# A change to a kernel

A Trainium2 kernel in raw Bass. Each change is traced through the code before it is run; then its result is given, and at the end why.

## The inputs

From the reference program:

~~~python
D_MODEL = 1024
BATCH = 1
SEQ = 256
DEPTH = 1
ATTN_HEADS = 8
HEAD_DIM = 64
ATTN_WIDTH = ATTN_HEADS * HEAD_DIM
IDX_HEADS = 8
IDX_DIM = 32
MAX_TOPK_KEYS = 256
Q_BLOCK = 64
SSD_HEADS = 8
SSD_HEAD_DIM = 64
SSD_WIDTH = SSD_HEADS * SSD_HEAD_DIM
SSD_GROUPS = 2
D_STATE = 128
CONV_WIDTH = 4
CHUNK = 128
MIX_WIDTH = ATTN_WIDTH + SSD_WIDTH
PEER_HEADS = 8
N_KEYS = 128
N_EXPERTS = N_KEYS * N_KEYS
PEER_QUERY_DIM = 256
PEER_HALF = PEER_QUERY_DIM // 2
PEER_SUB_TOPK = 16
PEER_TOPK = 16
TOK_BLOCK = 128
ROPE_THETA = 10000.0
LN_EPS = 1e-5
DEEPNORM_ALPHA = (2 * DEPTH) ** 0.25
DEEPNORM_BETA = (8 * DEPTH) ** -0.25
IN_SIZES = (ATTN_WIDTH, ATTN_WIDTH, ATTN_WIDTH, IDX_HEADS * IDX_DIM, IDX_DIM, IDX_HEADS,
            SSD_WIDTH, SSD_WIDTH + 2 * SSD_GROUPS * D_STATE, SSD_HEADS)
IN_WIDTH = sum(IN_SIZES)
SPLIT_POINTS = tuple(sum(IN_SIZES[:i + 1]) for i in range(len(IN_SIZES) - 1))
XBC_WIDTH = SSD_WIDTH + 2 * SSD_GROUPS * D_STATE
~~~

The reference program's inputs, by name, type and shape:

~~~text
x: float32 [1, 256, 1024]
positions: int32 [1, 256]
w_in: float32 [1, 1024, 3376]
conv_w: float32 [1, 4, 1024]
conv_b: float32 [1, 1024]
dt_bias: float32 [1, 8]
a_log: float32 [1, 8]
d_skip: float32 [1, 8]
ssm_norm_w: float32 [1, 512]
w_out: float32 [1, 1024, 1024]
ln1_g: float32 [1, 1024]
ln1_b: float32 [1, 1024]
peer_wq: float32 [1, 1024, 2048]
peer_k1: float32 [1, 128, 128]
peer_k2: float32 [1, 128, 128]
peer_u: float32 [1, 16384, 1024]
peer_v: float32 [1, 16384, 1024]
ln2_g: float32 [1, 1024]
ln2_b: float32 [1, 1024]
~~~

## The kernel

This version passes the check below. Parts that the changes do not touch are left out, as marked.

~~~python
from contextlib import ExitStack
import concourse.bass as bass
import numpy as np
from concourse import mybir
P = 128
D_MODEL, SEQ = 1024, 256
TILES = SEQ // P
KT = D_MODEL // P
HEADS, HEAD_DIM = 8, 64
ATTN_WIDTH = HEADS * HEAD_DIM
IDX_HEADS, IDX_DIM = 8, 32
TOPK_KEYS = min(256, SEQ // 4)
# ... lines 13 to 16 left out
CT = XBC_WIDTH // P
# ... lines 18 to 21 left out
PEER_HEADS, N_KEYS, PEER_TOPK = 8, 128, 16
SIDES = 2 * PEER_HEADS
UNITS = TILES * PEER_HEADS
SLOTS = PEER_TOPK
ROPE_THETA, LN_EPS = 10000.0, 1e-5
ALPHA = 2.0 ** 0.25
TWO_PI = 2.0 * np.pi
# ... lines 29 to 35 left out
PSUM_BANKS = 8
IDX_PARTS = [range(0, 1), range(1, 2), range(2, 4), range(4, 6), range(6, 8)]
WARM_MATMULS = 5
LAST_APART = 3
# ... lines 40 to 76 left out
def build_layer(nc, x, x_columns, positions, row_vectors, w_idx, w_q, w_in, ssm_norm_w,
# ... lines 78 to 82 left out
    EARLY_UNITS = len(early) // SLOTS
    LOOP_FIRST, LOOP_TURNS = PEER_HEADS + 1, 3
    assert LOOP_FIRST + 2 * LOOP_TURNS == UNITS - 1
    LN2_UNIT = 5
    LATE_QUERIES = {4 * 2 + 1 + n: (n % 2, 4 + n // 2) for n in range(2 * (PEER_HEADS - 4))}
    turn = early[-SLOTS:]
    assert len(early) == EARLY_UNITS * SLOTS and sorted(turn) == list(range(SLOTS))
    ctx = ExitStack()
    with ctx:
        def sb(name, words, dtype=f32):
            return ctx.enter_context(nc.sbuf_tensor(name, [P, words], dtype))
        def sem(name):
            return ctx.enter_context(nc.semaphore(name))
        CHUNK, SLOT = KT * 512, 2 * D_MODEL
        arena = sb("arena", SLOTS * SLOT)
        SCRATCH = 0
        def view(tensor, at, *dims):
            size = int(np.prod(dims))
            flat = tensor[:, at:at + size]
# ... lines 102 to 106 left out
        def chunk(position, columns=512):
            return view(arena, position * CHUNK, KT, columns)
        logits = view(arena, SCRATCH, HEADS, SEQ)
        RAW_LEN = SEQ + CONV_WIDTH - 1
        xbc_raw = view(arena, SCRATCH + 2048, CT, RAW_LEN)
        rope_a = view(arena, SCRATCH + 2048, 512)
        rope_b = view(arena, SCRATCH + 2560, 512)
        at = SCRATCH + 2048 + CT * RAW_LEN
        decay = view(arena, at, SSD_HEADS, P)
        turns = view(arena, at, 2 * TILES * HALF_FREQS)
        cum_rows = view(arena, at + 1024, P)
        idx_nat = view(arena, at + 640, TILES, 3 * P)
        xdt = view(arena, at + 1536, SSD_HEADS, 64)
        xdt_end = view(arena, at + 2048, SSD_HEADS, 64)
        state_t = view(arena, at + 2560, SSD_WIDTH)
        y_ssd = view(arena, at + 3072, SSD_HEADS, 64)
        b_nat = view(arena, at + 3584, GROUPS, P)
        freqs = view(arena, at + 3840, HALF_FREQS)
        assert at + 3840 + HALF_FREQS <= SCRATCH + 2 * CHUNK
        x_rows = sb("x_sb", TILES * D_MODEL)
        x_sb = view(x_rows, 0, TILES, D_MODEL)
# ... lines 128 to 145 left out
        probs_t = [view(mid, 2048, 1, HEADS, P), view(arena, SCRATCH, TILES, HEADS, P)]
# ... lines 147 to 149 left out
        ln_rows = sb("ln_gb", 2 * D_MODEL)
        ln_gb = view(ln_rows, 0, 2, D_MODEL)
# ... lines 152 to 174 left out
        stats, moments, rstd = sb("stats", 12), sb("moments", 2), sb("rstd", 1)
# ... lines 176 to 185 left out
        last_rows = ctx.enter_context(nc.sbuf_tensor("last_rows", [P, LAST_APART, 2], i32))
        alpha_ident = upper
        gate_e, gate_sum = sb("gate_e", 16), sb("gate_sum", 1)
        gate = ctx.enter_context(nc.sbuf_tensor("gate", [P, 2, 16], f32))
        dots = ctx.enter_context(nc.sbuf_tensor("dots", [P, 2, 16], f32))
        gelu = ctx.enter_context(nc.sbuf_tensor("gelu", [P, 2, 16], f32))
        weight = ctx.enter_context(nc.sbuf_tensor("weight", [P, 2, 16], f32))
        banks = [ctx.enter_context(nc.psum_tensor(f"bank{n}", [P, 512], f32)) for n in range(PSUM_BANKS)]
# ... lines 194 to 222 left out
        rows_in = [sem(f"rows_in{j}") for j in range(SLOTS)]
# ... lines 224 to 226 left out
        dots_ready, gelu_ready, weight_ready, diag_ready = (sem(n) for n in ("dots_ready", "gelu_ready", "weight_ready", "diag_ready"))
        slot_used, scaled_ready, sum_added = (sem(n) for n in ("slot_used", "scaled_ready", "sum_added"))
        sum_copied, half_back = ([sem(f"{n}{half}") for half in range(2)] for n in ("sum_copied", "half_back"))
        SUM_BACK = 6
        last_rows_ready, alpha_ready = sem("last_rows_ready"), sem("alpha_ready")
        last_values_in = [sem(f"last_values_in{n}") for n in range(LAST_APART)]
        result_ready, out_stored = sem("result_ready"), sem("out_stored")
        def bank(job):
            return banks[job_bank[job]]
# ... lines 236 to 246 left out
        def step_rows(source, some, columns):
            rows = source[some[0] * P * columns:(some[-1] + 1) * P * columns]
# ... lines 249 to 256 left out
        def head_weights(h):
# ... lines 258 to 263 left out
            return [view(wq_homes, 2 * KT * P, KT // 2, 2 * P), view(arena, 3 * SLOT, KT // 2, 2 * P)]
# ... lines 265 to 284 left out
        def slots_of(u):
            return early[u * SLOTS:(u + 1) * SLOTS] if isinstance(u, int) and u < EARLY_UNITS else turn
        def fills(u, j):
            slot = slots_of(u)[j]
            if isinstance(u, int) and u < EARLY_UNITS:
                return early[:u * SLOTS + j + 1].count(slot)
            return u - EARLY_UNITS + 1 + early.count(slot)
        def slot_groups(u):
            sizes = (4, 4, 4, 4)
            if isinstance(u, int):
                if u < 2:
                    sizes = (2,) * 8
                elif u == UNITS - 1:
                    sizes = (2,) * 4 + (1,) * 8
            ends = np.cumsum(sizes).tolist()
            return [range(end - size, end) for size, end in zip(sizes, ends)]
        def groups_done(u, g):
            if isinstance(u, int) and u < 2:
                return 8 * u + g + 1
            return 4 * u + 8 + g + 1
# ... lines 305 to 309 left out
        def _(sp):
            def load_chunk(name, source, first):
                sp.dma_start(chunk(places[name]), source[:, :, first:first + 512]).then_inc(w_in_sem[name], 16)
# ... lines 313 to 332 left out
            sp.dma_start(x_sb, x.rearrange("(t p) n -> p t n", p=P)).then_inc(x_in, 16)
            for place, source in ((norm_w[:, :], ssm_norm_w), (ln_gb[:, 0, :], ln1_g), (ln_gb[:, 1, :], ln1_b)):
                sp.dma_start(place, cast_rows(source)).then_inc(ln1_in, 16)
# ... lines 336 to 346 left out
            load_head(1)
            wait_job(sp, ("T_y", 1))
            load_part(3, 1)
            for h in range(4, PEER_HEADS):
                wait_job(sp, ("peer_q", 1, h - 4))
                load_head(h)
            sp.wait_ge(y_ready, TILES)
            for n, source in enumerate((ln2_g, ln2_b)):
                sp.dma_start(ln2_rows[2 * n:2 * n + 2, :], source.rearrange("(a b) -> a b", a=2)).then_inc(ln2_in, 16)
            for t in range(TILES):
                for half in range(2):
                    part = slice(half * 512, (half + 1) * 512)
                    sp.wait_ge(result_ready, 2 * t + half + 1)
                    sp.dma_start(out[t * P:(t + 1) * P, part], x_sb[:, t, part]).then_inc(out_stored, 16)
            sp.wait_ge(out_stored, 2 * 16 * TILES)
        @block.gpsimd
        def _(pool):
            pool.memset(warm, 0.0).then_inc(warm_ready, 1)
            pool.memset(ident[:, :], 0.0).then_inc(ident_step, 1)
            pool.memset(upper[:, :], 1.0).then_inc(ident_step, 1)
            pool.memset(causal[:, :], 0.0).then_inc(ident_step, 1)
            pool.wait_ge(ident_step, 3)
            pool.affine_select(out=ident[:, :], in_=ident[:, :], compare_op=ALU.not_equal, fill=1.0, base=0,
                               pattern=[[-1, P]], channel_multiplier=1).then_inc(consts_ready, 1)
            pool.affine_select(out=upper[:, :], in_=upper[:, :], compare_op=ALU.is_ge, fill=0.0, base=0,
                               pattern=[[1, P]], channel_multiplier=-1).then_inc(consts_ready, 1)
            pool.affine_select(out=causal[:, P:SEQ], in_=causal[:, P:SEQ], compare_op=ALU.is_ge, fill=NON_CAUSAL, base=0,
                               pattern=[[-1, P]], channel_multiplier=1).then_inc(consts_ready, 1)
            pool.iota(iota16[:, :], pattern=[[1, 16]], base=0, channel_multiplier=0,
                      allow_small_or_imprecise_dtypes=True).then_inc(consts_ready, 1)
            last_readers = {0: ("pv", 1), 2: ("T_y", 1), 3: ("peer_q", 1, 7), 5: ("proj_v", 1),
                            6: ("out", 1, 1), 7: ("out", 1, 1), 8: ("out", 1, 0), 9: ("out", 1, 0),
                            11: ("proj_xbc", 1, 0), 13: ("proj_xbc", 1, 1), 15: ("proj_z", 1)}
            def gather_unit(u, parity, n=SLOTS):
                if isinstance(u, int) and u == 0:
                    pool.wait_ge(first_experts, 1)
                else:
                    pool.wait_ge(experts_ready, u + 1)
                for j, slot in enumerate(slots_of(u)[:n]):
                    if isinstance(u, int) and u == 0 and j == 8:
                        pool.wait_ge(experts_ready, 1)
                    if isinstance(u, int) and u < EARLY_UNITS:
                        if j == 0:
                            pool.sem_inc(rows_asked, 1)
                        before = early[:u * SLOTS + j]
                        if slot in before:
                            pool.wait_ge(slot_used, len(before) - before[::-1].index(slot))
                        elif slot == 1:
                            pool.wait_ge(conv_ready, 2 * TILES)
                        elif slot in HALVES_READ:
                            pool.wait_ge(half_weights_read, HALVES_READ[slot])
                        else:
                            wait_job(pool, last_readers[slot])
                    else:
                        pool.wait_ge(slot_used, (u - 1) * SLOTS + j + 1)
                        pool.sem_inc(rows_asked, 1)
                    pool.indirect_dma_start(
                        out=arena[:, slot * SLOT:(slot + 1) * SLOT], out_offset=None, in_=expert_uv,
                        in_offset=bass.IndirectOffsetOnAxis(ap=expert[:, parity, j:j + 1], axis=0),
                    ).then_inc(rows_in[slot], 16)
            for u in range(LOOP_FIRST):
                gather_unit(u, u % 2)
            with pool.Fori(0, LOOP_TURNS) as i:
                for n in range(2):
                    gather_unit(2 * i + LOOP_FIRST + n, (LOOP_FIRST + n) % 2)
            gather_unit(UNITS - 1, 1, SLOTS - LAST_APART)
            u, half_rows = UNITS - 1, expert_uv.rearrange("e (s d) -> (e s) d", s=2)
            pool.wait_ge(last_rows_ready, 1)
            for part in range(2):
                for n in range(LAST_APART):
                    j = SLOTS - LAST_APART + n
                    at = slots_of(u)[j] * SLOT + part * D_MODEL
                    if part == 0:
                        pool.wait_ge(slot_used, (u - 1) * SLOTS + j + 1)
                        pool.sem_inc(rows_asked, 1)
                    pool.indirect_dma_start(
                        out=arena[:, at:at + D_MODEL], out_offset=None, in_=half_rows,
                        in_offset=bass.IndirectOffsetOnAxis(ap=last_rows[:, n, part:part + 1], axis=0),
                    ).then_inc(last_values_in[n] if part else rows_in[slots_of(u)[j]], 16)
        @block.tensor
        def _(pe):
            mm = nc.tensor.matmul
            def transposes(job, sources):
                wait_bank(pe, job)
                for n, source in enumerate(sources):
                    last = nc.tensor.transpose(bank(job)[:, n * P:(n + 1) * P], source, ident[:, :])
                last.then_inc(full(job), 1)
            def project(job, name, t, width=512, ks=range(KT)):
                if ks[0] == 0:
                    wait_bank(pe, job)
                for k in ks:
                    last = mm(bank(job)[:, 0:width], lhsT=x_t[:, k, t * P:(t + 1) * P], rhs=weight_rows(name, k, width),
                              start=k == 0, stop=k == KT - 1)
                    if job in (("proj_z", 1), ("proj_v", 1)) and k == KT // 2 - 1:
                        last.then_inc(half_weights_read, 1)
                if ks[-1] == KT - 1:
                    last.then_inc(full(job), 1)
            def project_xbc(t, n):
                job = ("proj_xbc", t, n)
                wait_bank(pe, job)
                for c in range(4):
                    for k in range(KT):
                        last = mm(bank(job)[:, c * P:(c + 1) * P], lhsT=weight_rows(f"xbc{n}", k)[:, c * P:(c + 1) * P],
                                  rhs=x_t[:, k, t * P:(t + 1) * P], start=k == 0, stop=k == KT - 1)
                last.then_inc(full(job), 1)
            def project_xbc_rows(t, n, ks=range(KT)):
                job = ("proj_xbc", t, n)
                if ks[0] == 0:
                    wait_bank(pe, job)
                for k in ks:
                    for c in range(4):
                        last = mm(bank(job)[:, c * P:(c + 1) * P], lhsT=weight_rows(f"xbc{n}", k)[:, c * P:(c + 1) * P],
                                  rhs=x_t[:, k, t * P:(t + 1) * P], start=k == 0 and c == 0, stop=k == KT - 1, skip_group_check=True)
                    if k == KT // 2 - 1:
                        last.then_inc(half_weights_read, 1)
                if ks[-1] == KT - 1:
                    last.then_inc(full(job), 1)
            def transposed_qk(s, t):
# ... lines 465 to 549 left out
            def transposed_h(t, half):
                pe.wait_ge(h_ready, 2 * t + half + 1)
                transposes(("T_h", t, half), [x_sb[:, t, k * P:(k + 1) * P] for k in range(4 * half, 4 * half + 4)])
# ... lines 553 to 558 left out
                        wait_bank(pe, job)
                    for k in range(KT):
                        if n == 0 and k % 4 == 0:
                            pe.wait_ge(h_t_ready, 2 * t + k // 4 + 1)
                        last = mm(bank(job)[:, n * P:(n + 1) * P], lhsT=head_row(h, k)[:, n * P:(n + 1) * P],
                                  rhs=h_t[:, k, t * P:(t + 1) * P], start=k == 0, stop=k == KT - 1)
                    if n == 1 or (t, h) == (0, 0):
                        last.then_inc(full(job), 1)
            def carry_state():
                job = ("state",)
                pe.wait_ge(b_nat_ready, 1)
                wait_bank(pe, job)
                for g in range(GROUPS):
                    heads = slice(g * GROUP_HEADS, (g + 1) * GROUP_HEADS)
                    last = mm(bank(job)[:, g * 256:(g + 1) * 256], lhsT=b_nat[:, g, :],
                              rhs=xdt_end[:, heads, :].rearrange("p a b -> p (a b)"), start=True, stop=True)
                last.then_inc(full(job), 1)
            def scores_of_keys(t, h):
                job = ("key_scores", t, h)
                if (t, h) == (0, 0):
                    job = ("first_scores",)
                    pe.wait_ge(first_side_taken, 1)
                    wait_bank(pe, job)
                    mm(bank(job)[:, 0:P], lhsT=queries_of(0, 0)[:, 0, :], rhs=keys_t[:, 0, :], start=True, stop=True).then_inc(full(job), 1)
                    project_xbc_rows(1, 0, range(3, 4))
                job, sides = ("key_scores", t, h), range((t, h) == (0, 0), 2)
                pe.wait_ge(peer_q_ready, query_order.index((t, h)) + 1)
                wait_bank(pe, job)
                for n in sides:
                    last = mm(bank(job)[:, n * P:(n + 1) * P], lhsT=queries_of(t, h)[:, n, :],
                              rhs=keys_t[:, n, :], start=True, stop=True)
                last.then_inc(full(job), 1)
            def sum_slots(u, tile, some=range(SLOTS), first_unit=False, last_unit=False):
                for j in some:
                    pe.wait_ge(scaled_ready, u * SLOTS + j + 1)
                    at = slots_of(u)[j] * SLOT + D_MODEL
                    for k in range(KT):
                        last = mm(banks[2 * tile + k // 4][:, (k % 4) * P:(k % 4 + 1) * P], lhsT=arena[:, at + k * P:at + (k + 1) * P],
                                  rhs=ident[:, :], is_transpose=True, start=first_unit and j == 0 and k % 4 == 0,
                                  stop=last_unit and j == SLOTS - 1, skip_group_check=True)
                    last.then_inc(slot_used, 1)
            def sum_back(t):
                for half in range(2):
                    pe.wait_ge(sum_copied[half], t + 1)
                    for n in range(4):
                        last = mm(banks[SUM_BACK + half][:, n * P:(n + 1) * P], lhsT=sum_t[:, 4 * half + n, :], rhs=ident[:, :],
                                  is_transpose=True, start=False, stop=t == 0, skip_group_check=True)
                    last.then_inc(half_back[half], 1)
            def add_residual(t):
                pe.wait_ge(alpha_ready, 1)
                for half in range(2):
                    mm(banks[SUM_BACK + half][:, :], lhsT=alpha_ident[:, :], rhs=x_sb[:, t, half * 512:(half + 1) * 512],
                       start=True, stop=False, skip_group_check=True)
            def sum_last_slots(u, some):
                for j in some:
                    pe.wait_ge(diag_ready, j + 1)
                    if j >= SLOTS - LAST_APART:
                        pe.wait_ge(last_values_in[j - SLOTS + LAST_APART], 16)
                    for half in range(2):
                        at = slots_of(u)[j] * SLOT + D_MODEL + half * 512
                        last = mm(banks[SUM_BACK + half][:, :], lhsT=diag[:, j % 8, :], rhs=arena[:, at:at + 512],
                                  start=False, stop=j == SLOTS - 1, skip_group_check=True)
                        if j == SLOTS - 1:
                            last.then_inc(half_back[half], 1)
                    if j < SLOTS - 1:
                        last.then_inc(slot_used, 1)
            def spread_ln2(part):
                job = ("ln2", part)
                pe.wait_ge(ln2_in, 2 * 16)
                wait_bank(pe, job)
                mm(bank(job)[:, :], lhsT=ident[0:4, part:part + 1].broadcast_to([4, P]), rhs=ln2_rows[0:4, :],
                   start=True, stop=True).then_inc(full(job), 1)
            def sum_group(u, g):
                sum_slots(u, u // PEER_HEADS, slot_groups(u)[g], first_unit=u % PEER_HEADS == 0)
            ATTN, SSD = range(0, 4), range(4, 8)
            pe.wait_ge(warm_ready, 1)
            for n in range(WARM_MATMULS):
                mm(bank(("proj_idx", 0))[:, 0:P], lhsT=warm[:, 0:P], rhs=warm[:, P:2 * P], start=True, stop=True)
            pe.wait_ge(consts_ready, 4)
            for part, some in enumerate(IDX_PARTS):
                pe.wait_ge(idx_in[part], 32)
                for t in range(TILES):
                    project(("proj_idx", t), "idx", t, IDX_COLS + SSD_HEADS, ks=some)
            for half in range(2):
                pe.wait_ge(w_in_sem[f"q{half}"], 16)
                project(("proj_q", 0), "q", 0, ks=range(4 * half, 4 * half + 4))
            project(("proj_q", 1), "q", 1)
            for t in range(TILES):
                pe.wait_ge(idx_nat_ready, t + 1)
                transposes(("T_idx", t), [idx_nat[:, t, n * P:(n + 1) * P] for n in range(3)])
            pe.wait_ge(keys_in, 16)
            pe.wait_ge(w_in_sem["k"], 16)
            project(("proj_k", 0), "k", 0)
            index_dots(0)
            project(("proj_k", 1), "k", 1)
            transposed_qk(0, 0)
            transposed_qk(1, 0)
            index_dots(1)
            pe.wait_ge(dta_ready, 1)
            running_sums(0)
            logits_of(0)
            for n in range(2):
                pe.wait_ge(w_in_sem[f"xbc{n}"], 16)
                project_xbc(0, n)
            transposed_probs(0)
            pe.wait_ge(w_in_sem["v"], 16)
            project(("proj_v", 0), "v", 0)
            pe.wait_ge(w_in_sem["z"], 16)
            project(("proj_z", 0), "z", 0, ks=range(0, 2))
            pe.wait_ge(silu_ready, 2)
            cb_and_xs(0)
            attend(0)
            project(("proj_z", 0), "z", 0, ks=range(2, 6))
            transposed_attention(0)
            y_diagonal(0)
            project(("proj_z", 0), "z", 0, ks=range(6, KT))
            project_out(0, 0, ATTN)
            transposed_y(0)
            project_out(0, 1, ATTN)
            for half in range(2):
                project_out(0, half, SSD)
            transposed_qk(0, 1)
            transposed_qk(1, 1)
            project_xbc_rows(1, 0, range(0, 3))
# ... lines 683 to 772 left out
            sum_last_slots(UNITS - 1, range(0, 4))
            sum_back(1)
            sum_last_slots(UNITS - 1, range(4, SLOTS))
        @block.scalar
        def _(act):
# ... lines 778 to 919 left out
            def weigh_slots(u, parity, g):
                last, group = isinstance(u, int) and u == UNITS - 1, slot_groups(u)[g]
                part = slice(group[0], group[-1] + 1)
                act.wait_ge(dots_ready, groups_done(u, g))
# ... lines 924 to 926 left out
                act.wait_ge(gelu_ready, groups_done(u, g))
                for j in group:
                    done = run(weight[:, parity, j:j + 1], gelu[:, parity, j:j + 1], ACT.Copy, scale=gate[:, parity, j:j + 1])
                done.then_inc(weight_ready, 1)
                act.wait_ge(weight_ready, groups_done(u, g))
                for j in group:
                    if last:
                        if j >= 8:
                            act.wait_ge(slot_used, u * SLOTS + j - 7)
                        run(diag[:, j % 8, :], ident[:, :], ACT.Copy, scale=weight[:, parity, j:j + 1]).then_inc(diag_ready, 1)
                    else:
                        at = slots_of(u)[j] * SLOT + D_MODEL
                        run(arena[:, at:at + D_MODEL], arena[:, at:at + D_MODEL], ACT.Copy,
                            scale=weight[:, parity, j:j + 1]).then_inc(scaled_ready, 1)
            def copy_sum(t):
                act.wait_ge(slot_used, ((t + 1) * PEER_HEADS - t) * SLOTS)
                for half in range(2):
                    run(sum_t[:, 4 * half:4 * half + 4, :], banks[2 * t + half][:, :].rearrange("p (a b) -> p a b", a=4),
# ... lines 945 to 952 left out
            def weigh_unit(u, parity):
                last = isinstance(u, int) and u == UNITS - 1
                if not last:
                    exp_gate(act, u + 1)
                for g in range(len(slot_groups(u))):
# ... lines 958 to 1066 left out
            weigh_unit(UNITS - 1, 1)
            root_of_variance(2 * TILES - 1)
        @block.vector
        def _(dve):
            count = [0, 0]
            def link(ins):
                count[0] += 1
                ins.then_inc(vec_step, 1)
                dve.wait_ge(vec_step, count[1] + count[0])
# ... lines 1076 to 1078 left out
            tt, ts, stt = nc.vector.tensor_tensor, nc.vector.tensor_scalar, nc.vector.scalar_tensor_tensor
# ... lines 1080 to 1091 left out
            for t in range(TILES):
                for s in range(2):
                    done = ts(sin_cos4[:, s, t, :], freqs, pos_f[:, t:t + 1], None, ALU.mult)
            link(done)
            for s in range(2):
                done = ts(turns[:, s * half:(s + 1) * half], sin_cos[:, s * half:(s + 1) * half], 1.0 / TWO_PI, 0.25 * s, ALU.mult, ALU.add)
            link(done)
            link(ts(turns, turns, ROUND_MAGIC, None, ALU.add))
            link(ts(turns, turns, ROUND_MAGIC, None, ALU.subtract))
            for part in (TWO_PI_HI, TWO_PI_MID, TWO_PI_LO):
                link(stt(sin_cos[:, :], turns, -part, sin_cos[:, :], ALU.mult, ALU.add))
            link(ts(sin_cos[:, half:], sin_cos[:, half:], float(np.pi / 2), None, ALU.add))
# ... lines 1104 to 1106 left out
            def rope(source, dest, heads, dim, t):
                first, n = (0, HEAD_DIM // 2) if dim == HEAD_DIM else (HEAD_DIM // 2, IDX_DIM // 2)
                sin, cos = (sin_cos4[:, s, t, first:first + n].unsqueeze(1).broadcast_to([P, 2 * heads, n]) for s in range(2))
                src = source.rearrange("p (h f) -> p h f", f=n)
# ... lines 1111 to 1116 left out
                return tt(d4[:, :, 1, :], a4[:, :, 1, :], b4[:, :, 0, :], ALU.add)
            IQ, IK = IDX_HEADS * IDX_DIM, IDX_DIM
            for t in range(TILES):
# ... lines 1120 to 1125 left out
                link(tt(dt_x[:, t * SSD_HEADS:(t + 1) * SSD_HEADS], bank(job)[:, IDX_COLS:IDX_COLS + SSD_HEADS], heads_in[:, 0:SSD_HEADS], ALU.add))
# ... lines 1127 to 1130 left out
            link(ts(dt_w[:, :], dt_e[:, :], 2.0, None, ALU.add))
# ... lines 1132 to 1135 left out
            for k in range(6, 0, -1):
                link(stt(dt_p[:, :], dt_p[:, :], 1.0 / (2 * k + 1), dt_w2[:, :], ALU.add, ALU.mult))
            link(stt(dt_p[:, :], dt_p[:, :], 1.0, dt_w[:, :], ALU.add, ALU.mult))
            link(ts(dt_x[:, :], dt_x[:, :], 0.0, None, ALU.max))
            link(stt(dt[:, :], dt_p[:, :], 2.0, dt_x[:, :], ALU.mult, ALU.add))
# ... lines 1141 to 1149 left out
            def sum_scores(t):
                nk = (t + 1) * P
                dve.wait_ge(rel_ready, t + 1)
                for h in range(IDX_HEADS):
                    before = causal[:, SEQ - nk:] if h == 0 else score[:, 0:nk]
                    ins = stt(score[:, 0:nk], rel[t][:, h, 0:nk], iw[:, t * IDX_HEADS + h:t * IDX_HEADS + h + 1], before, ALU.mult, ALU.add)
# ... lines 1156 to 1168 left out
            def convolve(t, n):
                dve.wait_ge(raw_ready, 2 * t + n + 1)
                for k in range(CONV_WIDTH - 1):
                    for c in range(4 * n, 4 * n + 4):
                        mine = xbc[:, c, t * P:(t + 1) * P]
                        ins = stt(mine, xbc_raw[:, c, t * P + k:t * P + k + P], conv_t[:, k * CT + c:k * CT + c + 1], mine, ALU.mult, ALU.add)
# ... lines 1175 to 1191 left out
            def take_logits(t):
# ... lines 1193 to 1195 left out
                for n in range(4):
# ... lines 1197 to 1199 left out
                    stt(logits[:, h:h + 3:2, 0:nk], bank_view(job, 2, nk), HEAD_DIM ** -0.5,
                        select_bias[:, t, 0:nk].unsqueeze(1).broadcast_to([P, 2, nk]), ALU.mult, ALU.add).then_inc(free(job), 1)
# ... lines 1202 to 1217 left out
                if t:
                    wait_job(dve, ("T_y", t - 1))
                tt(y_ssd, bank_view(job, SSD_HEADS, 64), heads_in[:, 2 * SSD_HEADS:].unsqueeze(2).broadcast_to([P, SSD_HEADS, 64]), ALU.mult)
                link(tt(xdt, bank_view(job, SSD_HEADS, 64), dt[:, mine].unsqueeze(2).broadcast_to([P, SSD_HEADS, 64]), ALU.mult))
                dve.sem_inc(free(job), 1)
                dve.wait_ge(decay_ready, t + 1)
                if t == 0:
                    link(tt(xdt_end, xdt, to_end[:, :].unsqueeze(2).broadcast_to([P, SSD_HEADS, 64]), ALU.mult))
                dve.sem_inc(xdt_ready, 1)
                for g in range(GROUPS):
                    heads = slice(g * GROUP_HEADS, (g + 1) * GROUP_HEADS)
                    ins = tt(decay[:, heads, :], decay[:, heads, :], cb_masked[:, g, :].unsqueeze(1).broadcast_to([P, GROUP_HEADS, P]), ALU.mult)
                ins.then_inc(decay_masked, 1)
            def take_attention(t):
                dve.wait_ge(probs_ready, t + 1)
                link(nc.vector.reciprocal(row_inv[:, :], row_sum[:, t * HEADS:(t + 1) * HEADS]))
                job = ("pv", t)
                wait_job(dve, job)
                if t:
                    wait_job(dve, ("T_attn", t - 1))
                tt(attn, bank_view(job, HEADS, HEAD_DIM), row_inv[:, :].unsqueeze(2).broadcast_to([P, HEADS, HEAD_DIM]),
                   ALU.mult).then_inc(free(job), 1)
                dve.wait_ge(free(job), use(job))
                dve.sem_inc(attn_ready, 1)
            def take_ssd(t):
                wide = lambda a: a.unsqueeze(2).broadcast_to([P, SSD_HEADS, 64])
                if t:
                    job = ("y_off",)
                    wait_job(dve, job)
                    link(tt(xdt_end, bank_view(job, SSD_HEADS, 64), wide(exp_cum[:, :]), ALU.mult))
                    dve.sem_inc(free(job), 1)
                    link(tt(y_ssd, y_ssd, xdt_end, ALU.add))
                job = ("y_diag", t)
                wait_job(dve, job)
                link(tt(y_ssd, bank_view(job, SSD_HEADS, 64), y_ssd, ALU.add))
                dve.sem_inc(free(job), 1)
                flat = y_ssd.rearrange("p a b -> p (a b)")
                dve.wait_ge(z_ready, t + 1)
                link(tt(flat, flat, z_silu[:, t, :], ALU.mult))
                for g in range(GROUPS):
                    part = flat[:, g * 256:(g + 1) * 256]
                    ins = stt(xdt.rearrange("p a b -> p (a b)")[:, g * 256:(g + 1) * 256], part, 1.0, part, ALU.mult, ALU.mult,
                              accum_out=squares[:, g:g + 1])
                link(ins)
                ts(rms[:, :], squares[:, :], 1.0 / 256, LN_EPS, ALU.mult, ALU.add).then_inc(rms_arg_ready, 1)
            def scale_ssd(t):
                flat = y_ssd.rearrange("p a b -> p (a b)")
                dve.wait_ge(rms_ready, t + 1)
                link(nc.vector.reciprocal(rms[:, :], rms[:, :]))
                for g in range(GROUPS):
                    part = slice(g * 256, (g + 1) * 256)
                    ins = stt(flat[:, part], flat[:, part], rms[:, g:g + 1], norm_w[:, part], ALU.mult, ALU.mult)
                ins.then_inc(y_ready, 1)
            halves = [slice(half * 512, (half + 1) * 512) for half in range(2)]
            def half_stats(t, half):
                add_mixed(t, half, halves[half])
                link(nc.vector.bn_stats(stats[:, 6 * half:6 * half + 6], x_sb[:, t, halves[half]]))
            def sum_stats(t, half):
                dve.wait_ge(half_back[half], 1 + 2 * t)
                link(nc.vector.bn_stats(stats[:, 6 * half:6 * half + 6], banks[SUM_BACK + half][:, :]))
            def centre(t, summed=False):
                link(nc.vector.bn_aggr(moments[:, :], stats[:, :]))
                ts(rstd[:, :], moments[:, 1:2], LN_EPS, None, ALU.add).then_inc(var_ready, 1)
                for half, part in enumerate(halves):
                    source = banks[SUM_BACK + half][:, :] if summed else x_sb[:, t, part]
                    ins = stt(x_sb[:, t, part], source, moments[:, 0:1], ln_gb[:, 0, part], ALU.subtract, ALU.mult)
                link(ins)
                if summed:
                    dve.sem_inc(sum_added, 2)
            def spread(t, n, done):
                dve.wait_ge(std_ready, n + 1)
                link(nc.vector.reciprocal(rstd[:, :], rstd[:, :]))
                for part in halves:
                    stt(x_sb[:, t, part], x_sb[:, t, part], rstd[:, :], ln_gb[:, 1, part], ALU.mult, ALU.add).then_inc(done, 1)
            def normalise(t, n, done, summed=False):
                centre(t, summed)
                spread(t, n, done)
            def add_mixed(t, half, part):
                job = ("out", t, half)
                wait_job(dve, job)
                stt(x_sb[:, t, part], x_sb[:, t, part], ALPHA, bank(job)[:, :], ALU.mult, ALU.add).then_inc(free(job), 1)
                dve.wait_ge(free(job), use(job))
            rope_qk(0, 0)
            rope_qk(0, 1)
            dve.wait_ge(keys_in, 16)
            rope_qk(1, 0)
            sum_scores(0)
            select_keys(0, range(0, 2))
            rope_qk(1, 1)
            select_keys(0, range(2, TOPK_KEYS // 8))
            dve.sem_inc(scratch_roped, 1)
            link(nc.vector.memset(xbc_raw[:, :, 0:CONV_WIDTH - 1], 0.0))
            take_cum(0)
            take_logits(0)
            sum_scores(1)
            convolve(0, 0)
            decay_argument(0)
            select_keys(1, range(0, 3))
            convolve(0, 1)
            select_keys(1, range(3, 5))
            source_side(0)
            take_attention(0)
            select_keys(1, range(5, 7))
            dve.wait_ge(ln1_in, 3 * 16)
            take_ssd(0)
            scale_ssd(0)
            select_keys(1, range(7, TOPK_KEYS // 8))
            dve.wait_ge(x_in, 16)
            for half in range(2):
                half_stats(0, half)
            normalise(0, 0, h_ready)
            take_logits(1)
            dve.sem_inc(searches, 1)
            def route_sides(u):
                first = isinstance(u, int) and u == 0
                if first:
                    halves_of = [bank(("first_scores",))[:, 0:P], bank(("key_scores", 0, 0))[:, P:2 * P]]
                    wait_job(dve, ("first_scores",))
                elif isinstance(u, int):
                    sides = scores_at(u).rearrange("p (s k) -> p s k", s=2)
                    halves_of = [sides[:, s, :] for s in range(2)]
                else:
                    sides = side_scores
                    halves_of = [sides[:, s, :] for s in range(2)]
# ... lines 1342 to 1365 left out
            def name_experts(parity, some, side=16):
# ... lines 1367 to 1377 left out
                link(nc.vector.tensor_reduce(picked[:, :, part], oh, AX.X, ALU.add))
                return stt(expert[:, parity, part], picked[:, 0, part], float(N_KEYS), picked[:, 1, part], ALU.mult, ALU.add)
            def name_first_pairs():
                few = view(mid, 2048, 8, 8)
                link(tt(few, top_v[:, 0, 0:8].unsqueeze(2).broadcast_to([P, 8, 8]),
                        top_v[:, 1, 0:8].unsqueeze(1).broadcast_to([P, 8, 8]), ALU.add))
# ... lines 1384 to 1391 left out
            def route_first_pairs():
                link(tt(cand, top_v[:, 0, :].unsqueeze(2).broadcast_to([P, 16, 16]),
                        top_v[:, 1, :].unsqueeze(1).broadcast_to([P, 16, 16]), ALU.add))
# ... lines 1395 to 1402 left out
            def route_pairs(parity):
                link(tt(cand, top_v[:, 0, :].unsqueeze(2).broadcast_to([P, 16, 16]),
                        top_v[:, 1, :].unsqueeze(1).broadcast_to([P, 16, 16]), ALU.add))
# ... lines 1406 to 1420 left out
                link(nc.vector.tensor_reduce(picked[:, :, :].rearrange("p s k -> p (s k)"), oh, AX.X, ALU.add))
                stt(expert[:, parity, :], picked[:, 0, :], float(N_KEYS), picked[:, 1, :], ALU.mult, ALU.add).then_inc(experts_ready, 1)
# ... lines 1423 to 1426 left out
            def dot_slots(u, tile, parity, g):
                for j in slot_groups(u)[g]:
                    slot = slots_of(u)[j]
                    dve.wait_ge(rows_in[slot], 16 * fills(u, j))
                    rows = arena[:, slot * SLOT:slot * SLOT + D_MODEL]
                    ins = stt(rows, x_rows[:, bass.ds(tile * D_MODEL, D_MODEL)], 1.0, rows,
                              ALU.mult, ALU.mult, accum_out=dots[:, parity, j:j + 1])
                ins.then_inc(dots_ready, 1)
            def dot_unit(u, tile, parity):
                last = isinstance(u, int) and u == UNITS - 1
# ... lines 1437 to 1440 left out
                for g in range(len(slot_groups(u))):
# ... lines 1442 to 1446 left out
                    if crossing and g == 2:
                        sum_stats(0, 1)
                        dve.wait_ge(ln2_ready, 4)
                        centre(0, summed=True)
                if crossing:
                    spread(0, TILES, result_ready)
            def scores_in(t, h):
                dve.wait_ge(scores_ready, score_order.index((t, h)) + 1)
            route_sides(0)
            route_first_pairs()
            finish_gate(0, 0)
            dot_slots(0, 0, 0, 0)
            convolve(1, 0)
            convolve(1, 1)
            dot_slots(0, 0, 0, 1)
            take_cum(1)
            decay_argument(1)
            dot_slots(0, 0, 0, 2)
            dot_slots(0, 0, 0, 3)
            scores_in(0, 1)
            route_sides(1)
            route_pairs(1)
            dot_slots(0, 0, 0, 4)
            dot_slots(0, 0, 0, 5)
            take_attention(1)
            source_side(1)
            dot_slots(0, 0, 0, 6)
            take_ssd(1)
            dot_slots(0, 0, 0, 7)
            scale_ssd(1)
            finish_gate(1, 1)
            scores_in(0, 2)
            route_sides(2)
            dot_slots(1, 0, 1, 0)
            dot_slots(1, 0, 1, 1)
            route_pairs(0)
            dot_slots(1, 0, 1, 2)
            for half in range(2):
                half_stats(1, half)
            centre(1)
            dot_slots(1, 0, 1, 3)
            spread(1, 1, h_ready)
            finish_gate(2, 0)
            for g in range(4, 8):
                dot_slots(1, 0, 1, g)
            dve.wait_ge(h_ready, 2 * TILES)
            dve.sem_inc(ln1_done, 1)
            for u in range(2, LOOP_FIRST):
                scores_in((u + 1) // PEER_HEADS, (u + 1) % PEER_HEADS)
                before = count[0]
                dot_unit(u, u // PEER_HEADS, u % 2)
                if u < PEER_HEADS:
                    per_unit = count[0] - before + 1
            dve.wait_ge(scores_ready, len(score_order))
            base = count[1]
            with dve.Fori(0, LOOP_TURNS) as i:
                for n in range(2):
                    count[1] = base + i * 2 * per_unit
                    dot_unit(2 * i + LOOP_FIRST + n, 1, (LOOP_FIRST + n) % 2)
            count[1] = base + (LOOP_TURNS - 1) * 2 * per_unit
            for part in range(2):
                ins = ts(last_rows[:, :, part], expert[:, 1, SLOTS - LAST_APART:], 2.0, float(part), ALU.mult, ALU.add)
            ins.then_inc(last_rows_ready, 1)
            dot_unit(UNITS - 1, TILES - 1, 1)
            for half in range(2):
                sum_stats(TILES - 1, half)
            normalise(TILES - 1, 2 * TILES - 1, result_ready, summed=True)
def kernel(**inputs):
    import concourse.bacc as bacc
    from concourse.bass_utils import run_bass_kernel_spmd
    row = lambda name: np.ascontiguousarray(np.asarray(inputs[name])[0])
    freqs = lambda d: (np.float32(ROPE_THETA) ** (-np.arange(0, d, 2, dtype=np.float32) / np.float32(d))).astype(np.float32)
    x, w_in = row("x"), row("w_in")
    by_step = lambda a: np.concatenate([a.reshape(KT, P, -1)[part[0]:part[-1] + 1].transpose(1, 0, 2).reshape(-1)
                                        for part in IDX_PARTS])
    arrays = {"x": x, "x_columns": by_step(x.T), "positions": np.ascontiguousarray(row("positions").reshape(TILES, P).T)}
    arrays["row_vectors"] = np.concatenate([freqs(HEAD_DIM), freqs(IDX_DIM), row("dt_bias"), row("a_log"), row("d_skip")])
    arrays["w_idx"] = by_step(np.concatenate([w_in[:, I0:Z0], w_in[:, DT0:]], axis=1))
    q_columns = w_in[:, Q0:Q0 + 512].reshape(2, KT // 2, P, 512).transpose(0, 2, 1, 3)
    arrays["w_q"] = np.ascontiguousarray(q_columns).reshape(2, P, KT // 2 * 512)
    taps = np.concatenate([row("conv_w"), row("conv_b")[None]]).reshape((CONV_WIDTH + 1) * CT, P)
    for name in ("w_in", "ssm_norm_w", "w_out", "ln1_g", "ln1_b", "peer_wq"):
        arrays[name] = row(name)
    by_head = arrays["peer_wq"].reshape(KT, P, PEER_HEADS, 2 * P).transpose(2, 1, 0, 3)
    arrays["peer_wq"] = np.ascontiguousarray(by_head).reshape(PEER_HEADS, P, KT * 2 * P)
    arrays["keys_and_taps"] = np.ascontiguousarray(np.concatenate([row("peer_k1").T, row("peer_k2").T, taps.T], axis=1))
    arrays["expert_uv"] = np.concatenate([row("peer_u"), row("peer_v")], axis=1)
    arrays["ln2_g"], arrays["ln2_b"] = row("ln2_g"), row("ln2_b")
    nc = bacc.Bacc("TRN2", target_bir_lowering=False, num_devices=1, dynamic_dma_scratch_size=4096)
    args = [nc.dram_tensor(f"in_{n}", a.shape, mybir.dt.from_np(a.dtype), kind="ExternalInput").ap() for n, a in arrays.items()]
    out = nc.dram_tensor("out", (SEQ, D_MODEL), mybir.dt.float32, kind="ExternalOutput").ap()
    build_layer(nc, *args, out)
    got = run_bass_kernel_spmd(nc, [{f"in_{n}": a for n, a in arrays.items()}], core_ids=[0])
    return got.results[0]["out"].reshape(1, SEQ, D_MODEL)
~~~

## The check

Each version is built for the chip and then run in the instruction-level simulator with its race detector on. The run must end, and the outputs must be finite and agree with the reference within bounds. A version can fail by a data race, a semaphore race, a deadlock, NaN or inf, wrong values, a read of memory that it has not written, or a refusal by the build. The simulator fills memory that was never written with NaN and refuses most reads of bytes that still belong to an earlier tile.

## Change 1, to the kernel above

~~~diff
--- before.py
+++ after.py
@@ -403,6 +403,7 @@
                     pool.indirect_dma_start(
                         out=arena[:, slot * SLOT:(slot + 1) * SLOT], out_offset=None, in_=expert_uv,
                         in_offset=bass.IndirectOffsetOnAxis(ap=expert[:, parity, j:j + 1], axis=0),
+                        bounds_check=112 * 128 - 1, oob_is_err=False,
                     ).then_inc(rows_in[slot], 16)
             for u in range(LOOP_FIRST):
                 gather_unit(u, u % 2)
~~~

### Trace

1. The single hunk adds `bounds_check=112 * 128 - 1, oob_is_err=False` to the `pool.indirect_dma_start` inside `gather_unit`. It touches the gathers from `expert_uv` into `arena[:, slot * SLOT:(slot + 1) * SLOT]`, indexed by `expert[:, parity, j:j + 1]`, with completion on `rows_in[slot]`. No semaphore, shape or bank is altered. The last split gather, over `half_rows`, is not altered.

2. Value of the bound: 112 * 128 - 1 = 14335. The table has N_EXPERTS = N_KEYS * N_KEYS = 128 * 128 = 16384 rows, built by `arrays["expert_uv"] = np.concatenate([row("peer_u"), row("peer_v")], axis=1)`. The valid indices are 0..16383, so rows 14336..16383 lie above the bound.

3. Which indices occur? `stt(expert[:, parity, :], picked[:, 0, :], float(N_KEYS), picked[:, 1, :], ALU.mult, ALU.add)` gives index = 128 * key1 + key2, each key 0..127. An index exceeds 14335 exactly when key1 >= 112. Key1 comes from the top 16 of 128 scores on side 0, so keys 112..127 are an eighth of the candidates. Nothing printed narrows key1.

4. How many occur? There are 256 tokens * 8 heads * 16 slots = 32768 picks; 13 of unit 15's 16 slots, and all slots of units 0..14, go through the bounded call. That is 15 * 16 + 13 = 253 gathers of 128 rows, 32384 rows. With key1 spread evenly, about 4048 rows are above the bound. The chance that none is above is negligible unless the inputs are special, and the input generator is not printed.

5. What does a row above the bound do? With `oob_is_err=False` the argument names say that the row raises no error and is not transferred; the Trainium skill does not say the exact treatment. The destination partition then keeps what the slot held. Clamping to row 14335 would instead deliver another expert's row. Either way the right row is absent.

6. Does the semaphore still rise? `dve.wait_ge(rows_in[slot], 16 * fills(u, j))` needs 16 per fill. The skill page on DMA has SWDGE post +1 from all 16 engines whatever the transfer shape. A skipped row changes the data descriptors and not the completion count, as far as that rule reaches. For slot 1 in a first fill the wait is for 16, and the count is met. No hang follows from these lines.

7. What are the stale bytes: NaN or finite? First fills: unit 0 waits, per slot, on `conv_ready`, `half_weights_read` or `wait_job(pool, last_readers[slot])`, each guarding earlier contents of the arena. Slot j covers words j * 2048..j * 2048 + 2047 and a weight chunk covers KT * 512 = 4096 words, two slots. `last_readers` lists slots 0, 2, 3, 5 to 9, 11, 13 and 15, all holding previous matrices such as `proj_z`, `out`, `proj_xbc`; the even slots 4, 10, 12 and 14 come through `HALVES_READ`. So the slots held weights, or scratch such as `logits` and `probs_t`, loaded earlier.

8. Could some scratch words be unwritten or non-finite? The scratch area in slots 0 to 3 began as `logits`, `xbc_raw` and others; slot 3 later holds head weights through `view(arena, 3 * SLOT, KT // 2, 2 * P)`, 4 * 256 = 1024 words. The rest of slot 3 is inside chunk positions 0 and 1, whose `places` are left out. Any gap would give NaN, but the printed lines do not establish one.

9. Middle trip: unit 5, slot refilled. The slot's u half was overwritten by `stt(rows, x_rows[...], 1.0, rows, ...)` with products, and the v half by ACT.Copy scaled with `weight`. A skipped row re-uses both: dot becomes sum of x * (x * old u), and value becomes weight * (old weight * v). All finite, all wrong. At unit 14 products could have been multiplied by x several times in rare runs of skips; still far below fp32 overflow.

10. Does this reach the output? `dots` feeds gelu and `weight`, then `sum_slots` adds the v half to banks, and LN2 normalises over the sum. An eighth of the terms per token wrong, first fills using weight-matrix data, alters nearly every token by a visible amount. The PEER term's size against ALPHA * x is not printed, so tolerance leaves a small doubt.

11. Ordering and build: the waits and increments are unchanged, so no new race. 14335 is a plain integer within 16384 rows, and both keywords fit an indirect gather; a refusal has no basis in the printed lines.

12. Weighing: the certain fault is that experts whose first key is 112 or more are not fetched, giving finite wrong values. NaN from an unwritten stretch of the arena ranks second. A pass needs inputs never picking key1 >= 112 or a loose bound. The forecast is that the run ends and the comparison fails.

Verdict before the run: it gives wrong values (chance of passing: 6 in 100).

### Result

The version produced NaN or inf.

~~~text
NonfiniteError: arena has 3072 nan elements, 2.34375%
~~~

## Trying a fix

Steps 2, 3 and 5 find the fault: `112 * 128 - 1` excludes real experts. The reported percentage implies 131072 elements, 128 partitions by `D_MODEL`, so the 3072 NaN likely lie in skipped rows of one half-slot in `arena`, step 8's unwritten words. The bound must reach the table's last row.

~~~diff
--- before.py
+++ after.py
@@ -404,5 +404,5 @@
                         out=arena[:, slot * SLOT:(slot + 1) * SLOT], out_offset=None, in_=expert_uv,
                         in_offset=bass.IndirectOffsetOnAxis(ap=expert[:, parity, j:j + 1], axis=0),
-                        bounds_check=112 * 128 - 1, oob_is_err=False,
+                        bounds_check=N_KEYS * N_KEYS - 1, oob_is_err=False,
                     ).then_inc(rows_in[slot], 16)
             for u in range(LOOP_FIRST):
~~~

With both keys in 0..127 the largest index is 16383, equal to the new bound, so every row of each bounded gather is fetched and no older bytes of `arena` are read. The bounds check stays and no wait or count changes. The remaining risk is an exclusive comparison at the bound, or a later fault such as the bounded call inside `pool.Fori`, which the NaN may have hidden; both look small. Chance of passing: 94 in 100.

The patched version passed the check.

The run confirms that a bound of 16383 passes; the patched version was not run on a chip. The patch cures the fault: every index that the code can form is fetched, and the bounds check stays. It gives up only the limit of 14335, and the new bound excludes no index that the code can form. The run does not show why the elements were NaN. "step 8's unwritten words" is a guess that rests partly on left-out lines, since the message names no slot.

## Why change 1 failed

The rule comes from the code: with `oob_is_err=False` a bound may exclude no index that `expert` can hold, because `dot_slots` reads all 128 partitions of a slot. Waits on `rows_in` count completion and not which rows arrived. Before the change the gather had no `bounds_check` argument, and the index arithmetic kept each row inside the table. A chip would likely be harmed too, because needed experts would be missing; whether it would see NaN or stale finite data was not run.

The trace in hindsight. Steps 2 to 5 reached the cause, and the patched version, which moves only the bound, bears it out. The forecast failed in the consequence. Step 5 took it from the argument names that the partition "keeps what the slot held"; that alone does not say whether those bytes are finite. Step 7 then inferred "the slots held weights, or scratch" from the waits before the gathers. A wait such as `wait_job(pool, last_readers[slot])` orders an earlier reader; it does not show that all 2048 words on all partitions hold finite data. Step 7's clause that the listed slots were "all holding previous matrices" is also false: slot 0 waits for `("pv", 1)`, and its words lie in scratch that holds `logits` and `probs_t`.

Step 9's "All finite, all wrong" rested on both, so it was unproved. Step 8 raised the possibility of NaN, and step 12 ranked it second; no run shows that the NaN lay in the area step 8 discussed. Step 8 also misplaced slot 3: its words 6144 to 8191 lie in chunk position 1 alone (words 4096 to 8191), not in positions 0 and 1. The check fills unwritten memory with NaN and fails a version on NaN. With a missing write into a reused buffer, NaN therefore deserved at least as much weight as wrong values.

The counts 253, 32384 and about 4048 recompute correctly, the last only if first keys are spread evenly. The 3072 elements of the message neither confirm nor refute that estimate for the whole run.

To carry over. When an indirect gather gains a bound with errors off, compare the bound with the largest index the code can form, and do not assume the skipped rows hold finite data: show who wrote those bytes, or expect NaN before the output comparison.
